# mLSTM chunk weights: the causal mask changes from a 0/1 multiply after the exponential to an additive bias before it, with constants and semaphores to match

A Trainium2 kernel in raw Bass, reviewed for correctness before it was run.

## The reference

~~~python
import jax, jax.numpy as jnp
from jax import lax
import numpy as np
D_MODEL = 1024
BATCH = 1
SEQ = 1024
DEPTH = 1
SB_HEADS = 8
SB_HEAD_DIM = 64
SB_WIDTH = SB_HEADS * SB_HEAD_DIM
Q_BLOCK = 128
ML_HEADS = 4
ML_HEAD_DIM = 128
ML_WIDTH = ML_HEADS * ML_HEAD_DIM
ML_CHUNK = 64
CONV_WIDTH = 4
N_BRANCH = 2
SPLIT_SIZES = (SB_WIDTH, SB_WIDTH, SB_WIDTH, SB_WIDTH,
               ML_WIDTH, ML_WIDTH, ML_WIDTH, ML_WIDTH, ML_WIDTH,
               ML_HEADS, ML_HEADS, D_MODEL, D_MODEL)
IN_COLS = 4 * SB_WIDTH + 5 * ML_WIDTH + 2 * ML_HEADS + N_BRANCH * D_MODEL
F_GATE_OFFSET = 4 * SB_WIDTH + 5 * ML_WIDTH + ML_HEADS
DEEPNORM_ALPHA = (2.0 * DEPTH) ** 0.25
DEEPNORM_BETA = (8.0 * DEPTH) ** -0.25
LN_EPS = 1e-5
kernel_name = "hybrid_stickbreak_mlstm_deepnorm_adaln"
def layer_norm(x, g, b):
    xf = x.astype(jnp.float32)
    mu = xf.mean(-1, keepdims=True)
    var = jnp.mean(jnp.square(xf - mu), -1, keepdims=True)
    return ((xf - mu) * lax.rsqrt(var + LN_EPS) * g + b).astype(x.dtype)
def causal_depthwise_conv(x, w, b):
    C = x.shape[-1]
    y = lax.conv_general_dilated(
        x, w[:, None, :].astype(x.dtype), window_strides=(1,),
        padding=[(CONV_WIDTH - 1, 0)], dimension_numbers=('NWC', 'WIO', 'NWC'),
        feature_group_count=C)
    return y + b
def to_heads(a, n_heads):
    B, S, W = a.shape
    return a.reshape(B, S, n_heads, W // n_heads).transpose(0, 2, 1, 3)
def from_heads(a):
    B, H, S, d = a.shape
    return a.transpose(0, 2, 1, 3).reshape(B, S, H * d)
def stick_breaking_attention(q, k, v):
    B, H, S, d = q.shape
    scale = d ** -0.5
    outs = []
    for blk in range(S // Q_BLOCK):
        q0 = blk * Q_BLOCK
        kend = q0 + Q_BLOCK
        qb = q[:, :, q0:kend]
        kb = k[:, :, :kend]
        vb = v[:, :, :kend]
        z = jnp.einsum('bhtd,bhsd->bhts', qb, kb).astype(jnp.float32) * scale
        t_idx = q0 + jnp.arange(Q_BLOCK)[:, None]
        s_idx = jnp.arange(kend)[None, :]
        causal = s_idx < t_idx
        log_beta = jax.nn.log_sigmoid(z)
        log_rem = jnp.where(causal, jax.nn.log_sigmoid(-z), 0.0)
        suffix = lax.cumsum(log_rem, axis=3, reverse=True) - log_rem
        attn = jnp.where(causal, jnp.exp(log_beta + suffix), 0.0)
        outs.append(jnp.einsum('bhts,bhsd->bhtd', attn.astype(vb.dtype), vb))
    return jnp.concatenate(outs, axis=2)
def mlstm_chunkwise(q, k, v, i_pre, log_f):
    B, H, S, dk = q.shape
    dv = v.shape[-1]
    L = ML_CHUNK
    NC = S // L
    q = q.astype(jnp.float32) * dk ** -0.5
    k = k.astype(jnp.float32)
    v = v.astype(jnp.float32)
    def to_chunks(a):
        return jnp.moveaxis(a.reshape(B, H, NC, L, *a.shape[3:]), 2, 0)
    xs = (to_chunks(q), to_chunks(k), to_chunks(v), to_chunks(i_pre), to_chunks(log_f))
    causal = jnp.tril(jnp.ones((L, L), dtype=bool))
    def step(carry, xs_c):
        C, n, m = carry
        qb, kb, vb, ib, fb = xs_c
        b = jnp.cumsum(fb, axis=-1)
        b_last = b[..., -1]
        D = jnp.where(causal, b[..., :, None] - b[..., None, :] + ib[..., None, :], -jnp.inf)
        inter = b + m[..., None]
        m_t = jnp.maximum(inter, D.max(-1))
        w_inter = jnp.exp(inter - m_t)
        s_mat = jnp.exp(D - m_t[..., None]) * jnp.einsum('bhtd,bhsd->bhts', qb, kb)
        num = (w_inter[..., None] * jnp.einsum('bhtd,bhde->bhte', qb, C)
               + jnp.einsum('bhts,bhse->bhte', s_mat, vb))
        den = w_inter * jnp.einsum('bhtd,bhd->bht', qb, n) + s_mat.sum(-1)
        h = num / jnp.maximum(jnp.abs(den), jnp.exp(-m_t))[..., None]
        g = b_last[..., None] - b + ib
        m_new = jnp.maximum(b_last + m, g.max(-1))
        decay = jnp.exp(b_last + m - m_new)
        wk = jnp.exp(g - m_new[..., None])
        C_new = decay[..., None, None] * C + jnp.einsum('bhs,bhsd,bhse->bhde', wk, kb, vb)
        n_new = decay[..., None] * n + jnp.einsum('bhs,bhsd->bhd', wk, kb)
        return (C_new, n_new, m_new), h
    init = (jnp.zeros((B, H, dk, dv), jnp.float32),
            jnp.zeros((B, H, dk), jnp.float32),
            jnp.zeros((B, H), jnp.float32))
    _, hs = lax.scan(step, init, xs)
    return jnp.moveaxis(hs, 0, 2).reshape(B, H, S, dv)
def head_norm(h, g):
    mu = h.mean(-1, keepdims=True)
    var = jnp.mean(jnp.square(h - mu), -1, keepdims=True)
    return from_heads((h - mu) * lax.rsqrt(var + LN_EPS)) * g
def hybrid_layer(x, c, w_ada, b_ada, w_in, b_in, conv_w, conv_b, ml_norm_g,
                 w_sb_proj, w_ml_proj, w_out, ln_g, ln_b):
    dtype = x.dtype
    mod = jax.nn.silu(c) @ w_ada + b_ada
    shift, scale, gate = jnp.split(mod, 3, axis=-1)
    h = x * (1.0 + scale[:, None, :]) + shift[:, None, :]
    proj = h @ w_in + b_in
    points = []
    acc = 0
    for size in SPLIT_SIZES[:-1]:
        acc += size
        points.append(acc)
    (sb_q, sb_k, sb_v, sb_z, ml_q, ml_k, ml_v, ml_o, ml_z,
     ml_i, ml_f, g_sb, g_ml) = jnp.split(proj, points, axis=-1)
    y_sb = stick_breaking_attention(to_heads(sb_q, SB_HEADS), to_heads(sb_k, SB_HEADS),
                                    to_heads(sb_v, SB_HEADS))
    y_sb = (from_heads(y_sb) * jax.nn.silu(sb_z)) @ w_sb_proj
    qk = jax.nn.silu(causal_depthwise_conv(jnp.concatenate([ml_q, ml_k], -1), conv_w, conv_b))
    mq, mk = jnp.split(qk, 2, axis=-1)
    i_pre = ml_i.astype(jnp.float32).transpose(0, 2, 1)
    log_f = jax.nn.log_sigmoid(ml_f.astype(jnp.float32)).transpose(0, 2, 1)
    hm = mlstm_chunkwise(to_heads(mq, ML_HEADS), to_heads(mk, ML_HEADS),
                         to_heads(ml_v, ML_HEADS), i_pre, log_f)
    hm = head_norm(hm, ml_norm_g).astype(dtype)
    y_ml = (hm * jax.nn.sigmoid(ml_o) * jax.nn.silu(ml_z)) @ w_ml_proj
    y = (jax.nn.sigmoid(g_sb) * y_sb + jax.nn.sigmoid(g_ml) * y_ml) @ w_out
    return layer_norm(DEEPNORM_ALPHA * x + (1.0 + gate[:, None, :]) * y, ln_g, ln_b)
def setup_inputs(seed: int = 0) -> dict:
    key = jax.random.key(seed)
    ks = jax.random.split(key, 14)
    D = D_MODEL
    nrm = lambda k, shape: jax.random.normal(k, shape, jnp.float32)
    x = nrm(ks[0], (BATCH, SEQ, D))
    c = nrm(ks[1], (BATCH, D))
    w_ada = nrm(ks[2], (DEPTH, D, 3 * D)) * (0.1 * D ** -0.5)
    b_ada = 0.01 * nrm(ks[3], (DEPTH, 3 * D))
    w_in = nrm(ks[4], (DEPTH, D, IN_COLS)) * D ** -0.5
    b_in = 0.02 * nrm(ks[5], (DEPTH, IN_COLS))
    b_in = b_in.at[:, F_GATE_OFFSET:F_GATE_OFFSET + ML_HEADS].add(
        jnp.linspace(3.0, 6.0, ML_HEADS, dtype=jnp.float32))
    conv_w = nrm(ks[6], (DEPTH, CONV_WIDTH, 2 * ML_WIDTH)) * CONV_WIDTH ** -0.5
    conv_b = 0.02 * nrm(ks[7], (DEPTH, 2 * ML_WIDTH))
    ml_norm_g = 1.0 + 0.02 * nrm(ks[8], (DEPTH, ML_WIDTH))
    w_sb_proj = nrm(ks[9], (DEPTH, SB_WIDTH, D)) * (SB_WIDTH ** -0.5 * DEEPNORM_BETA)
    w_ml_proj = nrm(ks[10], (DEPTH, ML_WIDTH, D)) * (ML_WIDTH ** -0.5 * DEEPNORM_BETA)
    w_out = nrm(ks[11], (DEPTH, D, D)) * (D ** -0.5 * DEEPNORM_BETA)
    ln_g = 1.0 + 0.02 * nrm(ks[12], (DEPTH, D))
    ln_b = 0.02 * nrm(ks[13], (DEPTH, D))
    return {"x": x, "c": c, "w_ada": w_ada, "b_ada": b_ada, "w_in": w_in, "b_in": b_in,
            "conv_w": conv_w, "conv_b": conv_b, "ml_norm_g": ml_norm_g,
            "w_sb_proj": w_sb_proj, "w_ml_proj": w_ml_proj, "w_out": w_out,
            "ln_g": ln_g, "ln_b": ln_b}
def reference(x, c, w_ada, b_ada, w_in, b_in, conv_w, conv_b, ml_norm_g,
              w_sb_proj, w_ml_proj, w_out, ln_g, ln_b):
    for l in range(DEPTH):
        x = hybrid_layer(x, c, w_ada[l], b_ada[l], w_in[l], b_in[l], conv_w[l], conv_b[l],
                         ml_norm_g[l], w_sb_proj[l], w_ml_proj[l], w_out[l], ln_g[l], ln_b[l])
    return x
_drawn_inputs = setup_inputs
def setup_inputs(seed=0):
    import zlib
    import numpy as np
    out = dict(_drawn_inputs(seed))
    spreads = {}
    factors = {'b_ada': 8.0, 'conv_b': 8.0, 'ml_norm_g': 8.0, 'ln_g': 2.89, 'ln_b': 2.747}
    for name, (base, spread) in spreads.items():
        noise = np.random.default_rng([zlib.crc32(name.encode()), seed]).standard_normal(out[name].shape)
        drawn = base * np.exp(spread * noise) if base else spread * noise
        out[name] = __import__('jax').numpy.asarray(drawn.astype(out[name].dtype))
    for name, factor in factors.items():
        out[name] = (out[name] * factor).astype(out[name].dtype)
    return out
~~~

## The kernel before

This version passed the check below.

Parts that the change does not touch are left out, as marked.

~~~python
from contextlib import ExitStack
import concourse.bass as bass
from concourse import mybir
ALU = mybir.AluOpType
ACT = mybir.ActivationFunctionType
F32 = mybir.dt.float32
F32R = mybir.dt.float32r
P = 128
D = 1024
S = 1024
KT = D // P
HALF = 512
W_SB = 512
W_ML = 512
NH = W_ML // P
NC = S // P
SB_SCALE = 64 ** -0.5
ML_SCALE = 128 ** -0.5
ALPHA = 2.0 ** 0.25
EPS = 1e-5
SOFT_CAP = 30.0
EXP_CAP = 2.0 ** 62
OFF_SB = [0, W_SB, 2 * W_SB, 3 * W_SB]
OFF_ML = [4 * W_SB + n * W_ML for n in range(5)]
OFF_IF = 4 * W_SB + 5 * W_ML
OFF_GSB = OFF_IF + 2 * NH
OFF_GML = OFF_GSB + D
ROW_B = 0
ROW_GSB = 36
ROW_GML = 44
ROW_CW = 52
ROW_CB = 84
ROW_NG = 92
ROW_ADA = 96
ROW_C = 120
JOB_MM = 3 * KT * 2
PRO_JOBS = 5
JOBS = ["mlk", "mlq", "mlv", "mlo", "mlz", "sbq", "sbk", "sbv", "sbz"]
JOBS_LAST = JOBS[:5] + ["gml0", "gsb0", "gsb1", "gsb2"]
NJ = len(JOBS)
GATE_0 = 3
J_GATES = PRO_JOBS + NH * NJ
J_MERGE = J_GATES + KT - GATE_0
J_OUT = J_MERGE + 3 * KT - 1
C_GATES, C_MERGE = 2 * J_GATES, 2 * J_MERGE
# ... lines 46 to 51 left out
SLOTS = [(tb, part) for tb in range(NC) for part in range(1 if tb < 4 else 2)]
NS = len(SLOTS)
# ... lines 54 to 69 left out
NCAP = caps(NS)
PRE = 48
ADA_FIRST = 3
# ... lines 73 to 97 left out
class Chain:
    def __init__(self, eng, semaphore):
        self.eng, self.semaphore, self.base, self.k, self.i, self.per = eng, semaphore, 0, 0, 0, 0
    def enter(self, i, per):
        self.i, self.per, self.k = i, per, 0
    def leave(self, rounds, where):
        assert self.k == self.per, (where, self.k, self.per)
        self.base, self.k, self.i, self.per = self.base + rounds * self.per, 0, 0, 0
    def mark(self, instruction):
        self.k += 1
        instruction.then_inc(self.semaphore, 1)
    def wait(self):
        self.eng.wait_ge(self.semaphore, self.i * self.per + (self.base + self.k))
    def __call__(self, instruction):
        self.mark(instruction)
        self.wait()
def build_kernel(nc, x, c, w_ada, b_ada, w_in, b_in, conv_w, conv_b, ml_norm_g, w_sb_proj, w_ml_proj, w_out,
                 ln_g, ln_b, out):
    ysb_dram = nc.dram_tensor("ysb_scratch", (NH, P, S), F32, kind="Internal").ap()
    bm_dram = nc.dram_tensor("bm_scratch", (NH, S), F32, kind="Internal").ap()
    yml_dram = nc.dram_tensor("yml_scratch", (NH, P, S), F32, kind="Internal").ap()
# ... lines 119 to 125 left out
    with ExitStack() as ctx:
        def sb(name, shape, dt=F32, to=None):
            return (to or ctx).enter_context(nc.sbuf_tensor(name, shape, dt))
        def sem(name):
            return ctx.enter_context(nc.semaphore(name))
        bank = [ctx.enter_context(nc.psum_tensor(f"bank{n}", [P, HALF], F32)) for n in range(8)]
        proj_ps, z_ps, y_ps, misc_ps = bank[0:2], bank[2:4], bank[4], bank[5:8]
        hH = sb("hH", [P, KT, S], F32R)
        hL = sb("hL", [P, KT, S], F32R)
        w_raw = sb("w_raw", [P, 3, 4, P])
        wH = sb("wH", [P, 3, 4, P], F32R)
        wL = sb("wL", [P, 3, 4, P], F32R)
        cols = sb("cols", [P, P])
        ncols = sb("ncols", [P, P])
        silu_c = sb("silu_c", [P, KT])
        r_bias = sb("r_bias", [P, 1])
        ident = sb("ident", [P, P])
        ones = sb("ones", [P, P])
        stat_out = sb("stat_out", [P, 2, 2, 6])
        small = sb("small", [P, 48])
        loop = ExitStack()
        lt = lambda name, shape, dt=F32: sb(name, shape, dt, loop)
        next_q, next_k = lt("next_q", [P, S]), lt("next_k", [P, S])
        next_v, next_g = lt("next_v", [P, S]), lt("next_g", [P, S])
        earlier = lt("earlier", [P, P])
        notbefore = lt("notbefore", [P, P])
        sel_all = lt("sel_all", [P, NH, P])
        tok = lt("tok", [P, NC, 4, NH])
        dec = lt("dec", [P, NC, NH])
        bm = lt("bm", [P, S])
        sig = lt("sig", [P, S])
        inner = ExitStack()
        it = lambda name, shape, dt=F32: sb(name, shape, dt, inner)
        qH, qL = it("qH", [P, S], F32R), it("qL", [P, S], F32R)
        kH, kL = it("kH", [P, S], F32R), it("kL", [P, S], F32R)
        v_tok = it("v_tok", [P, NC, P])
        g_cur = it("g_cur", [P, S])
        ez = [[it(f"ez{b}{h}", [P, HALF]) for h in range(2)] for b in range(2)]
        rem = [[it(f"rem{b}{h}", [P, HALF]) for h in range(2)] for b in range(2)]
        at_sb = [it(f"at{h}", [P, HALF]) for h in range(2)]
        y_stage = it("y_stage", [P, HALF])
        conv_in = it("conv_in", [P, 4 + S])
        m_q, m_k = it("m_q", [P, S]), it("m_k", [P, S])
        m_vraw = it("m_vraw", [P, S])
# ... lines 170 to 172 left out
        m_num = it("m_num", [P, NC, P + 1])
        m_w = it("m_w", [P, NC, P])
        m_state = it("m_state", [P, P + 1])
        m_s = it("m_s", [P, P])
# ... lines 177 to 221 left out
        w_in_s = [sem(f"weights_in{n}") for n in range(3)]
        consts = sem("consts_made")
        cols_done, c_exp, silu_done = sem("cols_done"), sem("c_exp"), sem("silu_done")
        ada_used, ada_done, mod_done = sem("ada_used"), sem("ada_done"), sem("mod_done")
# ... lines 226 to 230 left out
        filled = [sem(f"proj_filled{h}") for h in range(2)]
        drained = [sem(f"proj_drained{h}") for h in range(2)]
        m_filled = [sem(f"misc_filled{n}") for n in range(2)]
        m_drained = [sem(f"misc_drained{n}") for n in range(2)]
        bm_made, bm_out, bm_in = sem("bm_made"), sem("bm_out"), sem("bm_in")
        dec_filled, dec_drained = sem("dec_filled"), sem("dec_drained")
        sig_exp, sig_capped, sig_log, sig_done = sem("sig_exp"), sem("sig_capped"), sem("sig_log"), sem("sig_done")
        sig_used, g_made = sem("sig_used"), sem("g_made")
        o_capped, o_log, z_sum, m_gate_done = sem("o_capped"), sem("o_log"), sem("z_sum"), sem("m_gate_done")
        two = lambda name: [sem(f"{name}{h}") for h in range(2)]
        z_done, ex_done, ez_capped = two("z_done"), two("ex_done"), two("ez_capped")
        ln_done, rem_done = two("ln_done"), two("rem_done")
        scan_done, a_done = two("scan_done"), two("a_done")
        at_filled, at_out, pv_done = two("at_filled"), two("at_out"), two("pv_done")
        y_staged, y_stored = sem("y_staged"), sem("y_stored")
        pair_split, h_cols = sem("pair_split"), sem("h_cols_done")
        conv_acc, conv_done, conv_pad = sem("conv_acc"), sem("conv_done"), sem("conv_pad")
        conv_exp, conv_cap, conv_log, conv_sig = sem("conv_exp"), sem("conv_cap"), sem("conv_log"), sem("conv_sig")
        w_sum, w_exp, w_mask = sem("w_sum"), sem("w_exp"), sem("w_mask")
        state_zero = sem("state_zero")
        var_done, rstd_ln, rstd_exp = sem("var_done"), sem("rstd_ln"), sem("rstd_exp")
        hn_done, yml_stored = sem("hn_done"), sem("yml_stored")
        dve_step = sem("dve_step")
        y_in, yb_H, yb_L = [sem("y_in0"), sem("y_in1")], sem("yb_H"), sem("yb_L")
        raw_in, g_acc_step = [sem("gate_rows_in0"), sem("gate_rows_in1")], sem("g_acc_step")
        wo_in = [sem(f"w_out_in{n}") for n in range(7)]
        free = sem("loop_over")
        woH_done, woL_done = sem("woH_done"), sem("woL_done")
        g_capped, g_log, g_done = sem("gate_capped"), sem("gate_log"), sem("gate_sigmoid")
        yT_done, yH_done, yL_done, bc_in = sem("yT_done"), sem("yH_done"), sem("yL_done"), sem("broadcast_in")
        x_tile_in = [sem("x_tile_in0"), sem("x_tile_in1")]
        stored = [sem("stored0"), sem("stored1")]
        out_done, gate_done = sem("out_done"), sem("gate_done")
        nbias_done, normed = sem("mean_rstd_done"), sem("normed")
        block = ctx.enter_context(nc.Block())
        M_PRO, M_PER = [10, 9], [20, 20]
        F_V, F_MK, F_MV, F_CHUNK, F_HN = 0, 1, 2, 3, 19
# ... lines 268 to 281 left out
        GROUP = {"sbq": 0, "sbk": 1, "sbv": 2, "sbz": 3, "mlq": 4, "mlk": 5, "mlv": 6, "mlo": 7, "mlz": 8}
        H_NEXT, H_TAP, H_CB, H_NG, H_NEG = 9, {"q": 18, "k": 22}, {"q": 26, "k": 27}, 28, 32
# ... lines 284 to 287 left out
        def _(sp):
# ... lines 289 to 300 left out
            def load(slot, src, split):
                if split is not None:
                    sp.wait_ge(wL_done, split)
                sp.dma_start(w_raw[:, slot, :, 0:src.shape[2]], src).then_inc(w_in_s[slot], 16)
            def pro_load(g):
                n, q = divmod(g, 2)
                off, width = ([(OFF_IF, 2 * NH)] + [(o, P) for o in OFF_SB])[n]
                load(g % 3, w_in_v[:, 4 * q:4 * q + 4, off:off + width], g - 2 if g >= 3 else None)
            for g in range(3):
                pro_load(g)
# ... lines 311 to 334 left out
            def merge_loads(m, u, first):
                fixed = (lambda z: z) if isinstance(m, int) else sp.snap
                start = [fixed(m * P + OFF_GML), fixed(m * P)]
                for q, (src, n) in enumerate([(w_in_v[:, 0:4], 0), (w_in_v[:, 4:8], 0), (w_sbp_v, 1), (w_mlp_v, 1)]):
                    if first and q < 2:
                        continue
                    split = None if q == 2 and not first else fixed(merge_chunk(m, q) + ((q == 1) - 2))
                    load(merge_slot(u, q), src[:, :, bass.ds(start[n], P)], split)
            merge_loads(0, 0, True)
# ... lines 344 to 363 left out
                at_ = [fixed(r * 2 + q) for q in range(4)]
                done = [fixed(r * 2 + q + 1) for q in range(2)]
                for q in range(2):
                    sp.wait_ge(out_done, done[q])
                    sp.dma_start(out_v[:, bass.ds(at_[q], 1)], res[:, q:q + 1]).then_inc(stored[q], 16)
                    if not last:
                        sp.dma_start(x_in[:, q:q + 1], x_v[:, bass.ds(at_[2 + q], 1)]).then_inc(x_tile_in[q], 16)
            with sp.Fori(0, NC // 2 - 1) as r:
                pair(r, False)
            pair(NC // 2 - 1, True)
            for q in range(2):
                sp.wait_ge(stored[q], 16 * (NC // 2))
        @block.gpsimd
        def _(pool):
            g = nc.gpsimd
            g.memset(ident[:], 0.0).then_inc(consts, 1)
            g.memset(ones[:], 1.0).then_inc(consts, 1)
            g.memset(sel_all[:], 0.0).then_inc(consts, 1)
            pool.wait_ge(consts, 3)
            g.affine_select(out=ident[:], in_=ident[:], compare_op=ALU.not_equal, fill=1.0, base=0,
                            pattern=[[-1, P]], channel_multiplier=1).then_inc(consts, 1)
            g.affine_select(out=earlier[:], in_=ones[:], compare_op=ALU.is_gt, fill=0.0, base=0,
                            pattern=[[-1, P]], channel_multiplier=1).then_inc(consts, 1)
            g.affine_select(out=notbefore[:], in_=ones[:], compare_op=ALU.is_ge, fill=0.0, base=0,
                            pattern=[[1, P]], channel_multiplier=-1).then_inc(consts, 1)
            g.affine_select(out=sel_all[:], in_=sel_all[:], compare_op=ALU.not_equal, fill=1.0, base=0,
                            pattern=[[-1, NH], [0, P]], channel_multiplier=1).then_inc(consts, 1)
            pool.wait_ge(consts, 7)
            g.affine_select(out=sel_all[:], in_=sel_all[:], compare_op=ALU.not_equal, fill=1.0, base=-32,
                            pattern=[[-1, NH], [0, P]], channel_multiplier=1).then_inc(consts, 1)
            pool.dma_start(r_bias[0:2 * NH, :], b_in[0, OFF_IF:OFF_GSB].rearrange("(p a) -> p a", a=1))\
                .then_inc(bias_in, 16)
            pool.wait_ge(m_filled[0], KT + 1)
            pool.wait_ge(m_filled[1], KT)
            for z in (r_i, r_f, r_if):
                g.memset(z[:], 0.0).then_inc(rows_zero, 1)
            g.memset(r_one[:], 1.0).then_inc(rows_zero, 1)
            pool.wait_ge(rows_zero, 4)
            g.memset(r_one[:, 0:S:P], 0.0).then_inc(rows_zero, 1)
            pool.wait_ge(drained[1], 1)
            for q in range(4):
                pool.dma_start(r_f[32 * q:32 * q + NH, :], r_if[NH:2 * NH, :]).then_inc(rows_in, 16)
                pool.dma_start(r_i[32 * q:32 * q + NH, :], r_if[0:NH, :]).then_inc(rows_in, 16)
            pool.wait_ge(bm_made, 1)
            pool.dma_start(bm_dram[:, :], bm[0:NH, :]).then_inc(bm_out, 16)
            def weights_of(i, s):
                w = n_keys(s)
                for h in range(2):
                    e, r = ez[s % 2][h][:, 0:w], rem[s % 2][h][:, 0:w]
                    pool.wait_ge(scan_done[h], i * NS + s + 1)
                    g.tensor_tensor(e, e, r, ALU.mult).then_inc(a_done[h], 1)
            with pool.Fori(0, NH - 1) as i:
                for s in range(NS):
                    weights_of(i, s)
            for s in range(NS):
                weights_of(NH - 1, s)
            pool.wait_ge(free, 1)
            pool.wait_ge(y_stored, 16 * (2 * NH + 1))
            pool.wait_ge(yml_stored, 16 * (NH + 1))
            def load_y(n):
                if n >= 2:
                    pool.wait_ge(yb_L, n - 1)
                pool.dma_start(stage[:, n % 2], (ysb_dram if n < NH else yml_dram)[n % NH]).then_inc(y_in[n % 2], 16)
            def load_gate_rows(k):
                if k >= 2:
                    pool.wait_ge(g_acc_step, k - 1)
                pool.dma_start(raw[:, k % 2], w_ada_v[:, k, 2 * D:3 * D]).then_inc(raw_in[k % 2], 16)
            for n in range(NH):
                load_y(2 * n)
                load_y(2 * n + 1)
                load_gate_rows(2 * n)
                load_gate_rows(2 * n + 1)
            with pool.Fori(1, NC // 2) as r:
                for q in range(2):
                    pool.wait_ge(yH_done, r * 2 + q + 1)
                    g.tensor_tensor(yL[:, q], yT[:, :, bass.ds(r * 2 * P + q * P, P)], yH[:, q], ALU.subtract)\
                        .then_inc(yL_done, 1)
        @block.tensor
        def _(pe):
            t = nc.tensor
            def split_product(ps, lhs, rhs, k, kt, done=None):
                (aH, aL), (bH, bL) = lhs, rhs
                t.matmul(ps, aH, bH, start=k == 0, stop=False)
                t.matmul(ps, aH, bL, start=False, stop=False)
                return t.matmul(ps, aL, bH, start=False, stop=k == kt - 1)
            def project(i, lo, hi, base_job=None):
                for n in range(lo, hi):
                    j, r = divmod(n, JOB_MM)
                    half, r = divmod(r, JOB_MM // 2)
                    k, term = divmod(r, 3)
                    number = job(i, j) if base_job is None else base_job + j
                    first = chunk(i, 2 * j) if base_job is None else 2 * (base_job + j)
                    slot0 = (2 * PRO_JOBS + 2 * j if base_job is None else first) % 3
                    if half == 0 and term == 0 and k % 4 == 0:
                        pe.wait_ge(wL_done, first + (k // 4 + 1))
                    if r == 0:
                        pe.wait_ge(drained[half], number)
                    slot = (slot0 + k // 4) % 3
                    w = (wL if term == 2 else wH)[:, slot, k % 4]
                    a = (hL if term == 1 else hH)[:, k, halves(half)]
                    ins = t.matmul(proj_ps[half][:], w, a, start=(r == 0), stop=(r == JOB_MM // 2 - 1))
                    if r == JOB_MM // 2 - 1:
                        ins.then_inc(filled[half], 1)
                    elif half == 1 and r == 11:
                        ins.then_inc(w_first_used, 1)
            pe.wait_ge(consts, 4)
            pe.wait_ge(params_in, 16 * 7)
            t.transpose(misc_ps[0][:, 0:P], prm[:], ident[:]).then_inc(m_filled[0], 1)
            for f in range(2 * KT):
                half, d = divmod(f, KT)
                n = f % 2
                if d == 0:
                    pe.wait_ge(x_rows_in, 16 * NC)
                if f // 2 + (1 - n) > 0:
                    pe.wait_ge(m_drained[n], f // 2 + (1 - n))
                for q in range(4):
                    ins = t.transpose(misc_ps[n][:, q * P:(q + 1) * P], x_rows[:, 4 * half + q, d * P:(d + 1) * P],
                                      ident[:])
                ins.then_inc(m_filled[n], 1)
            for d in range(KT):
                if d == 0:
                    pe.wait_ge(ada_used, 2 * KT)
                for what in range(2):
                    col = what * KT + d
                    ins = t.matmul(z_ps[d >= ADA_FIRST][:, col:col + 1], a_acc[:, what, d * P:(d + 1) * P],
                                   ones[:, 0:1], start=True, stop=True)
                if d + 1 in (ADA_FIRST, KT):
                    ins.then_inc(ada_done, 1)
# ... lines 492 to 690 left out
        def _(act):
# ... lines 692 to 720 left out
            def bias_copy(dst, half, number, bias, rows=P):
                act.wait_ge(filled[half], number + 1)
                ps = (misc_ps if rows < P else proj_ps)[half]
                a.activation(dst, ps[0:rows, :], ACT.Identity, bias=bias, scale=1.0)\
                    .then_inc(drained[half], 1)
            def exp_into_sig(dst, half, number, bias, nbias, used=None):
                act.wait_ge(filled[half], number + 1)
                if used is not None:
# ... lines 729 to 879 left out
            def load_forget_row(i):
                row = bm_dram[i:i + 1, :] if isinstance(i, int) else bm_dram[bass.ds(i, 1), :]
                act.wait_ge(bm_out, 16)
                act.wait_ge(yml_stored, i * 16 + 16)
                act.dma_start(m_w[:].rearrange("p c t -> p (c t)"), row.broadcast_to((P, S))).then_inc(bm_in, 16)
            def place1(i, s):
                if s == 0:
                    load_forget_row(i)
                    token_major(i, F_V, v_tok)
            def place2(i, s):
                if s == 0:
                    conv_exps(i, 0)
                if s == 1:
                    conv_sigmoid(i, 0)
                    act.wait_ge(w_sum, i + 1)
                    a.activation(m_w[:], m_w[:], ACT.Exp).then_inc(w_exp, 1)
                if s == 3:
                    token_major(i, F_MV, m_vtok)
            def iteration(i, last):
# ... lines 899 to 939 left out
                dst = yml_dram[i] if isinstance(i, int) else yml_dram[bass.ds(i, 1)].rearrange("a p s -> (a p) s")
                act.dma_start(dst, m_w[:].rearrange("p a b -> p (a b)")).then_inc(yml_stored, 16)
            with act.Fori(0, NH - 1) as i:
                iteration(i, False)
# ... lines 944 to 1025 left out
        def _(dve):
# ... lines 1027 to 1031 left out
            link(v.tensor_scalar(cols[:, 0:4], cols[:, 0:4], SB_SCALE, None, ALU.mult))
            v.tensor_scalar(ncols[:], cols[:], -1.0, None, ALU.mult).then_inc(m_drained[0], 1)
            dve.wait_ge(m_drained[0], 1)
            dve.sem_inc(cols_done, 1)
# ... lines 1036 to 1040 left out
            def ada_rows(n):
# ... lines 1042 to 1044 left out
                if k == 0:
                    v.tensor_scalar(acc, a_raw[:, n % 4], silu_c[:, 0:1], None, ALU.mult).then_inc(ada_used, 1)
                else:
                    dve.wait_ge(ada_used, n - 1)
                    v.scalar_tensor_tensor(out=acc, in0=a_raw[:, n % 4], scalar=silu_c[:, k:k + 1], in1=acc,
                                           op0=ALU.mult, op1=ALU.add).then_inc(ada_used, 1)
            for n in range(2 * KT):
                if n < KT:
# ... lines 1053 to 1094 left out
            def row_logs():
                dve.wait_ge(f_ln, 2)
                link(v.tensor_scalar(r_e[:], r_e[:], -1.0, -SOFT_CAP, ALU.mult, ALU.max))
                link(v.tensor_tensor(r_f[:], r_f[:], r_e[:], ALU.min))
                v.tensor_tensor_scan(r_b[:], r_one[:], r_f[:], 0.0, ALU.mult, ALU.add).then_inc(dve_step, 1)
                link.k += 1
                link(v.tensor_tensor_scan(r_m[:], r_f[:], r_i[:], 0.0, ALU.add, ALU.max))
            def row_columns():
# ... lines 1103 to 1107 left out
                v.tensor_copy(r_q[r, 0:P], bm[r, 0:P]).then_inc(tok_done, 1)
                before = by(r_m[r, :])[:, 0:NC - 1, P - 1:P].to_broadcast((32, NC - 1, P))
                v.tensor_tensor(by(r_q[r, :])[:, 1:NC], by(bm[r, :])[:, 1:NC], before, ALU.add).then_inc(q_rows, 1)
                r = slice(64, 96)
                v.tensor_scalar(r_q[r, :], r_m[r, :], -1.0, None, ALU.mult).then_inc(q_rows, 1)
                r = slice(96, 128)
                ends = by(bm[r, :])[:, :, P - 1:P].to_broadcast((32, NC, P))
                v.tensor_tensor(by(r_q[r, :]), by(r_e[r, :]), ends, ALU.add).then_inc(q_rows, 1)
            for n in range(PRO_JOBS):
                for half in range(2):
# ... lines 1118 to 1141 left out
            dve.sem_inc(bm_made, 1)
            link.base, link.k = link.base + link.k, 0
            def head_columns(i, last):
                dve.wait_ge(drained[1], job(i, 0))
# ... lines 1146 to 1168 left out
                width = 9 if last else 18
                v.tensor_scalar(h_col[:, H_NEG:H_NEG + width], h_col[:, 0:width], -1.0, None, ALU.mult)\
                    .then_inc(h_cols, 1)
                v.memset(m_state[:], 0.0).then_inc(state_zero, 1)
# ... lines 1173 to 1178 left out
            def cap_odds(i, s):
                w = n_keys(s)
                for h in range(2):
# ... lines 1182 to 1184 left out
                    if before:
                        v.tensor_scalar(e[:, 0:before], e[:, 0:before], EXP_CAP, None, ALU.min)\
                            .then_inc(ez_capped[h], 1)
                    if diagonal(s):
                        v.scalar_tensor_tensor(out=e[:, before:w], in0=e[:, before:w], scalar=EXP_CAP,
                                               in1=earlier[:], op0=ALU.min, op1=ALU.mult).then_inc(ez_capped[h], 1)
            def stick_left(i, s):
                w = n_keys(s)
                for h in range(2):
# ... lines 1194 to 1198 left out
                    back = r[:, 0:w][:, ::-1]
                    v.tensor_tensor_scan(back, back, ones[:, 0:1].to_broadcast((P, w)), first, ALU.mult, ALU.min)\
                        .then_inc(scan_done[h], 1)
            def gate_y(i, tc):
# ... lines 1203 to 1206 left out
            def tasks(i, lo, hi, last):
                for what, n, half in events(lo, hi):
# ... lines 1209 to 1212 left out
                    if what == "o_cap":
                        for h in range(2):
                            dve.wait_ge(drained[h], job(i, 3) + 1)
                        v.tensor_scalar(m_gate[:], m_gate[:], EXP_CAP, None, ALU.min).then_inc(o_capped, 1)
                    elif what == "z_cap":
                        cap_sig(i * 2 + 1)
                    elif what == "z_sum":
                        dve.wait_ge(sig_log, i * 2 + 2)
                        dve.wait_ge(o_log, i + 1)
                        v.tensor_tensor(sig[:], sig[:], m_gate[:], ALU.add).then_inc(z_sum, 1)
                    elif what == "z_mul":
                        dve.wait_ge(drained[1], job(i, 4) + 1)
# ... lines 1225 to 1228 left out
            def cap_sig(use):
                dve.wait_ge(sig_exp, use * 2 + 2)
                v.tensor_scalar(sig[:], sig[:], EXP_CAP, None, ALU.min).then_inc(sig_capped, 1)
            def pair_gate(i):
                dve.wait_ge(sig_done, i * 2 + 1)
                v.tensor_tensor(g_cur[:], next_g[:], sig[:], ALU.mult).then_inc(sig_used, 1)
                dve.wait_ge(sig_used, i * 2 + 1)
            def conv_sum(i, k):
# ... lines 1237 to 1240 left out
                dve.wait_ge(drained[half], job(i, k // 2) + 1)
                link(v.tensor_scalar(dst, src(3), tap(3), h_col[:, H_CB[which]:H_CB[which] + 1], ALU.mult, ALU.add))
                for j in (2, 1):
                    link(v.scalar_tensor_tensor(out=dst, in0=src(j), scalar=tap(j), in1=dst, op0=ALU.mult,
                                                op1=ALU.add))
                v.scalar_tensor_tensor(out=dst, in0=src(0), scalar=tap(0), in1=dst, op0=ALU.mult, op1=ALU.add)\
                    .then_inc(conv_acc, 1)
            def conv_bound(i, k):
                dve.wait_ge(conv_exp, i * 2 + k + 1)
                v.tensor_scalar(conv_buffer(k), conv_buffer(k), EXP_CAP, None, ALU.min).then_inc(conv_cap, 1)
            def conv_silu(i, k):
                dst = (m_k, m_q)[k][:].rearrange("p (c t) -> p c t", t=P)
                dve.wait_ge(conv_sig, i * 2 + k + 1)
                v.scalar_tensor_tensor(out=dst, in0=conv_buffer(k), scalar=ML_SCALE if k else 1.0, in1=dst,
                                       op0=ALU.mult, op1=ALU.mult).then_inc(conv_done, 1)
            def chunk_weights(i):
                dve.wait_ge(bm_in, i * 16 + 16)
                u = h_tok[:, 0, :].unsqueeze(2).to_broadcast((P, NC, P))
                link(v.tensor_tensor(m_w[:], m_w[:], u, ALU.add))
                v.tensor_scalar(m_w[:], m_w[:], 0.0, None, ALU.min).then_inc(w_sum, 1)
            def mask_chunk_weights(i):
                dve.wait_ge(w_exp, i + 1)
                v.tensor_tensor(m_w[:], m_w[:], notbefore[:].unsqueeze(1).to_broadcast((P, NC, P)), ALU.mult)\
                    .then_inc(w_mask, 1)
            def weighted_keys(i):
                for n in range(2):
                    dve.wait_ge(m_filled[n], m_count(n, i, F_MK) + 1)
                    w = h_tok[:, 3, 4 * n:4 * n + 4].unsqueeze(2).to_broadcast((P, 4, P))
                    v.tensor_tensor(m_ktok[:, 4 * n:4 * n + 4], misc_ps[n][:].rearrange("p (a b) -> p a b", a=4), w,
                                    ALU.mult).then_inc(m_drained[n], 1)
            def chunk_scores(i, cc):
                dve.wait_ge(m_filled[0], m_count(0, i, F_CHUNK + 2 * cc) + 1)
                if cc == 0:
                    dve.wait_ge(w_mask, i + 1)
                v.tensor_tensor(m_s[:], misc_ps[0][:, 0:P], m_w[:, cc], ALU.mult).then_inc(m_drained[0], 1)
                dve.wait_ge(m_filled[1], m_count(1, i, F_CHUNK + 2 * cc) + 2)
                v.scalar_tensor_tensor(out=m_state[:], in0=m_state[:], scalar=h_dec[:, cc:cc + 1],
                                       in1=misc_ps[1][:, 0:P + 1], op0=ALU.mult, op1=ALU.add)\
                    .then_inc(m_drained[1], 1)
            def aggregate(cc):
                link.mark(v.bn_aggr(mv[:, cc], stat[:, cc]))
            def chunk_values(i, cc):
                dve.wait_ge(m_filled[0], m_count(0, i, F_CHUNK + 2 * cc) + 2)
                v.tensor_scalar(m_tmp[:], misc_ps[1][:, 2 * P:3 * P + 1], h_tok[:, 1, cc:cc + 1], None, ALU.mult)\
                    .then_inc(m_drained[1], 1)
                dve.wait_ge(m_drained[1], m_count(1, i, F_CHUNK + 2 * cc) + 2)
                v.tensor_tensor(m_num[:, cc], misc_ps[0][:, 2 * P:3 * P + 1], m_tmp[:], ALU.add)\
                    .then_inc(m_drained[0], 1)
                if cc:
                    aggregate(cc - 1)
                dve.wait_ge(m_drained[0], m_count(0, i, F_CHUNK + 2 * cc) + 2)
                link.mark(v.bn_stats(stat[:, cc], m_num[:, cc, 0:P]))
            def newton(y, var, tmp):
                link(v.tensor_tensor(tmp, y, y, ALU.mult))
                link(v.scalar_tensor_tensor(out=tmp, in0=var, scalar=EPS, in1=tmp, op0=ALU.add, op1=ALU.mult))
                link(v.tensor_scalar(tmp, tmp, -0.5, 1.5, ALU.mult, ALU.add))
                link(v.tensor_tensor(y, y, tmp, ALU.mult))
            def norm_head(i):
# ... lines 1299 to 1313 left out
            def gate_head(i):
                for n in range(2):
                    dve.wait_ge(m_gate_done, i + 1)
                    dve.wait_ge(m_filled[n], m_count(n, i, F_HN) + 1)
                    v.scalar_tensor_tensor(out=m_w[:, 4 * n:4 * n + 4].rearrange("p a b -> p (a b)"),
                                           in0=misc_ps[n][:], scalar=h_col[:, H_NG:H_NG + 1],
                                           in1=m_gate[:, halves(n)], op0=ALU.mult, op1=ALU.mult)\
# ... lines 1321 to 1340 left out
            def iteration(i, last):
                segs, end = segments()
                split_pair(i)
                cap_sig(i * 2)
                head_columns(i, last)
                tasks(i, -1, 24, last)
                conv_sum(i, 0)
                tasks(i, 24, PRE, last)
                for s in range(NS):
                    p0, p1, p2, p3 = segs[s]
                    place0(i, s)
                    cap_odds(i, s)
                    if s == 2:
                        conv_silu(i, 0)
                    if s == 3:
                        conv_bound(i, 1)
                    if s == 5:
                        gate_y(i, 0)
                    tasks(i, p0, p1, last)
                    stick_left(i, s)
                    if s == 2:
                        mask_chunk_weights(i)
                    if s == 3:
                        conv_silu(i, 1)
                    if s >= 4:
                        chunk_values(i, s - 4)
                    tasks(i, p1, p2, last)
                    place1(i, s)
                    place2(i, s)
                    tasks(i, p2, p3, last)
                norm_head(i)
                tasks(i, segs[-1][3], end, last)
                gate_y(i, 1)
                if last:
                    for g in range(C_GATES + 2, C_GATES + 5):
                        split_low(g % 3, g + 1)
                gate_head(i)
            per = 48
            with dve.Fori(0, NH - 1) as i:
                link.enter(i, per)
# ... lines 1381 to 1383 left out
            iteration(NH - 1, True)
            link.base, link.k = link.base + link.k, 0
            dve.sem_inc(free, 1)
            def cap_gate(n, job_number):
                z = gate_buffer(n) if isinstance(n, int) else sigm
                for half in range(2):
                    dve.wait_ge(drained[half], job_number + 1)
                v.tensor_scalar(z[:], z[:], EXP_CAP, None, ALU.min).then_inc(g_capped, 1)
            def gate_sum(k):
                dve.wait_ge(raw_in[k % 2], 16 * (k // 2 + 1))
                if k == 0:
                    v.tensor_scalar(g_acc[:], raw[:, 0], silu_c[:, 0:1], None, ALU.mult).then_inc(g_acc_step, 1)
                else:
                    v.scalar_tensor_tensor(out=g_acc[:], in0=raw[:, k % 2], scalar=silu_c[:, k:k + 1], in1=g_acc[:],
                                           op0=ALU.mult, op1=ALU.add).then_inc(g_acc_step, 1)
                dve.wait_ge(g_acc_step, k + 1)
            def branch_low(n):
# ... lines 1401 to 1418 left out
            def merge_tile(m, u, first, last):
# ... lines 1420 to 1438 left out
                for half in range(2):
# ... lines 1440 to 1444 left out
                    dve.wait_ge(drained[half], merge_job(m, 2) + 1)
                    v.tensor_tensor(row(half), row(half), m_prod[:], ALU.add).then_inc(yT_done, 1)
                    dve.wait_ge(yT_done, m * 2 + (half + 1))
                if not last:
# ... lines 1449 to 1468 left out
            for n in range(2):
                dve.wait_ge(m_filled[n], m_count(n, NH, 0) + 1)
                h = halves(n)
                v.scalar_tensor_tensor(out=gate1[:, h], in0=misc_ps[n][:], scalar=1.0, in1=gate1[:, h],
                                       op0=ALU.add, op1=ALU.add).then_inc(gate_done, 1)
            dve.wait_ge(gate_done, 2)
            def finish_tile(r, q):
                row = res[:, q]
                dve.wait_ge(normed, r * 2 + q + 1)
                link(v.tensor_tensor(row, row, lng[:], ALU.mult))
                v.tensor_tensor(row, row, lnb[:], ALU.add).then_inc(out_done, 1)
            def norm_tile(r, q, first, last):
                row = res[:, q]
                if not first:
                    dve.wait_ge(stored[q], r * 16)
                for part in ((0,), (1,)) if q and last else ((0, 1),):
# ... lines 1485 to 1493 left out
                    link(v.scalar_tensor_tensor(out=row[:, h], in0=x_in[:, q, h], scalar=ALPHA, in1=row[:, h],
                                                op0=ALU.mult, op1=ALU.add))
                    for half in part:
                        link.mark(v.bn_stats(stat_out[:, q, half], row[:, halves(half)]))
# ... lines 1498 to 1513 left out
            out_pair(0, True, False)
            link.base, link.k = link.base + link.k, 0
            with dve.Fori(1, NC // 2 - 1) as r:
                link.enter(r - 1, 16)
# ... lines 1518 to 1521 left out
_INS = ["x", "c", "w_ada", "b_ada", "w_in", "b_in", "conv_w", "conv_b", "ml_norm_g", "w_sb_proj", "w_ml_proj",
        "w_out", "ln_g", "ln_b"]
def kernel(**inputs):
# ... lines 1525 to 1529 left out
    for name in _INS:
        a = _np.ascontiguousarray(inputs[name])
        arrays[f"in_{name}"] = a
        args.append(nc.dram_tensor(f"in_{name}", a.shape, mybir.dt.from_np(a.dtype), kind="ExternalInput").ap())
    out = nc.dram_tensor("out_y", (1, S, D), F32, kind="ExternalOutput").ap()
# ... lines 1535 to 1538 left out
~~~

## The change

The causal mask on the within-chunk mLSTM weights used to be a separate VectorE pass over `m_w` after ScalarE's `Exp`. The new version builds a `[P, P]` constant `barred`, which is 0 where a key may be seen and -1e4 elsewhere. It adds that constant in the same `scalar_tensor_tensor` that clips the exponent at 0, so `Exp` itself gives 0 on barred places. This saves a 1024-column VectorE instruction per head, the `mask_chunk_weights` step and the `w_mask` semaphore.

~~~diff
--- before.py
+++ after.py
@@ -19,8 +19,9 @@
 ALPHA = 2.0 ** 0.25
 EPS = 1e-5
 SOFT_CAP = 30.0
 EXP_CAP = 2.0 ** 62
+BARRED = -1.0e4
 OFF_SB = [0, W_SB, 2 * W_SB, 3 * W_SB]
 OFF_ML = [4 * W_SB + n * W_ML for n in range(5)]
 OFF_IF = 4 * W_SB + 5 * W_ML
 OFF_GSB = OFF_IF + 2 * NH
@@ -147,9 +148,9 @@
         lt = lambda name, shape, dt=F32: sb(name, shape, dt, loop)
         next_q, next_k = lt("next_q", [P, S]), lt("next_k", [P, S])
         next_v, next_g = lt("next_v", [P, S]), lt("next_g", [P, S])
         earlier = lt("earlier", [P, P])
-        notbefore = lt("notbefore", [P, P])
+        barred = lt("barred", [P, P])
         sel_all = lt("sel_all", [P, NH, P])
         tok = lt("tok", [P, NC, 4, NH])
         dec = lt("dec", [P, NC, NH])
         bm = lt("bm", [P, S])
@@ -245,9 +246,9 @@
         y_staged, y_stored = sem("y_staged"), sem("y_stored")
         pair_split, h_cols = sem("pair_split"), sem("h_cols_done")
         conv_acc, conv_done, conv_pad = sem("conv_acc"), sem("conv_done"), sem("conv_pad")
         conv_exp, conv_cap, conv_log, conv_sig = sem("conv_exp"), sem("conv_cap"), sem("conv_log"), sem("conv_sig")
-        w_sum, w_exp, w_mask = sem("w_sum"), sem("w_exp"), sem("w_mask")
+        w_sum, w_exp = sem("w_sum"), sem("w_exp")
         state_zero = sem("state_zero")
         var_done, rstd_ln, rstd_exp = sem("var_done"), sem("rstd_ln"), sem("rstd_exp")
         hn_done, yml_stored = sem("hn_done"), sem("yml_stored")
         dve_step = sem("dve_step")
@@ -378,18 +379,19 @@
             g = nc.gpsimd
             g.memset(ident[:], 0.0).then_inc(consts, 1)
             g.memset(ones[:], 1.0).then_inc(consts, 1)
             g.memset(sel_all[:], 0.0).then_inc(consts, 1)
-            pool.wait_ge(consts, 3)
+            g.memset(barred[:], 0.0).then_inc(consts, 1)
+            pool.wait_ge(consts, 4)
             g.affine_select(out=ident[:], in_=ident[:], compare_op=ALU.not_equal, fill=1.0, base=0,
                             pattern=[[-1, P]], channel_multiplier=1).then_inc(consts, 1)
             g.affine_select(out=earlier[:], in_=ones[:], compare_op=ALU.is_gt, fill=0.0, base=0,
                             pattern=[[-1, P]], channel_multiplier=1).then_inc(consts, 1)
-            g.affine_select(out=notbefore[:], in_=ones[:], compare_op=ALU.is_ge, fill=0.0, base=0,
+            g.affine_select(out=barred[:], in_=barred[:], compare_op=ALU.is_ge, fill=BARRED, base=0,
                             pattern=[[1, P]], channel_multiplier=-1).then_inc(consts, 1)
             g.affine_select(out=sel_all[:], in_=sel_all[:], compare_op=ALU.not_equal, fill=1.0, base=0,
                             pattern=[[-1, NH], [0, P]], channel_multiplier=1).then_inc(consts, 1)
-            pool.wait_ge(consts, 7)
+            pool.wait_ge(consts, 8)
             g.affine_select(out=sel_all[:], in_=sel_all[:], compare_op=ALU.not_equal, fill=1.0, base=-32,
                             pattern=[[-1, NH], [0, P]], channel_multiplier=1).then_inc(consts, 1)
             pool.dma_start(r_bias[0:2 * NH, :], b_in[0, OFF_IF:OFF_GSB].rearrange("(p a) -> p a", a=1))\
                 .then_inc(bias_in, 16)
@@ -465,9 +467,9 @@
                     if r == JOB_MM // 2 - 1:
                         ins.then_inc(filled[half], 1)
                     elif half == 1 and r == 11:
                         ins.then_inc(w_first_used, 1)
-            pe.wait_ge(consts, 4)
+            pe.wait_ge(consts, 5)
             pe.wait_ge(params_in, 16 * 7)
             t.transpose(misc_ps[0][:, 0:P], prm[:], ident[:]).then_inc(m_filled[0], 1)
             for f in range(2 * KT):
                 half, d = divmod(f, KT)
@@ -1256,13 +1258,11 @@
             def chunk_weights(i):
                 dve.wait_ge(bm_in, i * 16 + 16)
                 u = h_tok[:, 0, :].unsqueeze(2).to_broadcast((P, NC, P))
                 link(v.tensor_tensor(m_w[:], m_w[:], u, ALU.add))
-                v.tensor_scalar(m_w[:], m_w[:], 0.0, None, ALU.min).then_inc(w_sum, 1)
-            def mask_chunk_weights(i):
-                dve.wait_ge(w_exp, i + 1)
-                v.tensor_tensor(m_w[:], m_w[:], notbefore[:].unsqueeze(1).to_broadcast((P, NC, P)), ALU.mult)\
-                    .then_inc(w_mask, 1)
+                v.scalar_tensor_tensor(out=m_w[:], in0=m_w[:], scalar=0.0,
+                                       in1=barred[:].unsqueeze(1).to_broadcast((P, NC, P)),
+                                       op0=ALU.min, op1=ALU.add).then_inc(w_sum, 1)
             def weighted_keys(i):
                 for n in range(2):
                     dve.wait_ge(m_filled[n], m_count(n, i, F_MK) + 1)
                     w = h_tok[:, 3, 4 * n:4 * n + 4].unsqueeze(2).to_broadcast((P, 4, P))
@@ -1270,9 +1270,9 @@
                                     ALU.mult).then_inc(m_drained[n], 1)
             def chunk_scores(i, cc):
                 dve.wait_ge(m_filled[0], m_count(0, i, F_CHUNK + 2 * cc) + 1)
                 if cc == 0:
-                    dve.wait_ge(w_mask, i + 1)
+                    dve.wait_ge(w_exp, i + 1)
                 v.tensor_tensor(m_s[:], misc_ps[0][:, 0:P], m_w[:, cc], ALU.mult).then_inc(m_drained[0], 1)
                 dve.wait_ge(m_filled[1], m_count(1, i, F_CHUNK + 2 * cc) + 2)
                 v.scalar_tensor_tensor(out=m_state[:], in0=m_state[:], scalar=h_dec[:, cc:cc + 1],
                                        in1=misc_ps[1][:, 0:P + 1], op0=ALU.mult, op1=ALU.add)\
@@ -1357,10 +1357,8 @@
                     if s == 5:
                         gate_y(i, 0)
                     tasks(i, p0, p1, last)
                     stick_left(i, s)
-                    if s == 2:
-                        mask_chunk_weights(i)
                     if s == 3:
                         conv_silu(i, 1)
                     if s >= 4:
                         chunk_values(i, s - 4)
~~~

## The check

The check is the build for the chip, then a run in the instruction-level simulator with its race detector on. The run must end, and the outputs must be finite and agree with the reference within bounds. The ways it can end:

A. it passes
B. a data race: two accesses to the same memory (SBUF, PSUM or DRAM) that nothing orders, a PSUM bank conflict among them
C. a semaphore race: a wait that different increments can meet, or an increment or clear that is not ordered with a wait and can change what the wait sees
D. deadlock or hang: instructions wait on each other for ever, whether the build finds the cycle, the simulator stops, or the run times out
E. NaN or inf turns up in an output or on the way
F. wrong values: finite, but they differ from the reference by more than the check allows
G. a read of memory that was never written or still holds another tile's data, or an access out of bounds
H. the build refuses the kernel: no space, an operand or instruction that the hardware rules do not allow, or a check of the builder such as low-precision accumulation
I. the chip stops the program with an error

## The review, before the run

**Counts on `consts`.** This carries the most risk, because one extra memset shifts every later value.
- Only Pool increments it. The four memsets give 1 to 4, and `pool.wait_ge(consts, 4)` covers all of them before any `affine_select` reads `ones`, `ident`, `sel_all` or `barred`.
- The selects then give `ident` 5, `earlier` 6, `barred` 7 and `sel_all` 8. `pool.wait_ge(consts, 8)` precedes the second `sel_all` select, which makes 9.
- TensorE's first transpose needs `ident`. Its wait moved from 4 to 5, which is exactly that select.
- No other wait on `consts` is visible. An unchanged wait for 8 in an omitted part would now pass before the last `sel_all` write, so this is the place that deserves the least trust.
- `sel_all` should not need such a wait. Pool issues the `rows_zero` memsets and the `rows_in` DMAs after it, and the row computations that precede any head selection depend on those.

**Constant `barred` to VectorE.** It is now read in `chunk_weights`, earlier in the iteration than `notbefore` was.
- It is written in the Pool prologue, before the `r_i`, `r_f` and `r_one` memsets and the row DMAs. VectorE's `row_logs` consumes those long before the head loop.
- `earlier`, the select just before it, is already read by `cap_odds` at the first diagonal slot under the same ordering.

**Mask geometry.** The select keeps the input where `-p + j >= 0`, as the old one did. The old form kept 1 and filled 0; the new one keeps 0 and fills -1e4. The kept region, j >= p with keys on partitions, is unchanged.

**`m_w` through one head.**
- The DMA fills `m_w`, and `dve.wait_ge(bm_in, i * 16 + 16)` guards the add.
- `link(...)` makes VectorE wait for that add before the in-place `scalar_tensor_tensor`, which increments `w_sum`.
- ScalarE waits for `w_sum` at i + 1 and runs `Exp` in place, incrementing `w_exp`.
- `chunk_scores` waits for `w_exp` at i + 1 when `cc == 0`. Later chunks follow on the same engine.
- `gate_head` overwrites `m_w` after those reads. The next load waits for `yml_stored`, so reuse is closed.

**Semaphore trips.** `w_sum` and `w_exp` each rise once per head, for three loop trips and one unrolled head, so i + 1 is exact. All visible uses of `w_mask` and `notbefore` are gone. `chunk_weights` still makes one `link` call and the removed function made none, so `per = 48` still holds.

**Deadlock.** VectorE formerly waited for `w_exp` at s == 2. It now waits for the same value later, at the first chunk score, where it used to wait for the mask. ScalarE produces it at s == 1 after `w_sum`, so no new cycle appears.

**Lost ordering.** The old wait also told VectorE that ScalarE had passed s == 1. The visible work in between carries its own waits: `conv_silu` on `conv_sig`, `conv_bound` on `conv_exp`, `weighted_keys` on `m_filled`. No PSUM access depended on the mask step.

**Operand rules.** `out` and `in0` are the same `[P, 8, 128]` pattern. `in1` uses the zero-step broadcast the old multiply used. `cap_odds` already combines an immediate scalar with `ALU.min` in this instruction. All operands are SBUF fp32 starting at partition 0. `barred` replaces a tensor of equal size.

**Numerics.** Allowed entries stay `min(x, 0) + 0`, bit for bit up to the sign of zero. Barred entries are at most -10000, and fp32 exp reaches zero near -104, so `Exp` returns 0 there. The Trainium skill's page "ScalarE: Activation LUTs" gives 0 for exp at -inf and describes clamping outside the table's range. The bias is finite, so no inf minus inf or zero times inf can arise, and `m_s` stays finite.

Chances: A 86%, B 5%, C 2%, D 1%, E 1%, F 2%, G 1%, H 2%, I 0%.

Forecast: A

## The result

The version passed the check. It also gave the right result on a Trainium2 chip.

## An earlier try

An earlier version of this change failed with a data race:

~~~text
RaceCondition: Single-core race (core 0)
WRITE(sel_all) without proper synchronization with prior op READ(sel_all) which is Pool instruction #11, but this WRITE is only synchronized with Pool instructions through #7.
Prior Instruction I-523 :  PL TensorScalarAffineSelect out=[dt.float32@barred_set:[[128, 128], [1, 128]]] in=[R[Pool_val_-971227136_524], dt.float32@sel_all_set:[[512, 128], [1, 128]]] base=0 pattern=[[1, 128]] channel_multiplier=-1 compare_op=AluOpType.is_ge fill_value=nan  update:S[consts_made]++1
Current Instruction I-526 :  PL TensorScalarAffineSelect out=[dt.float32@sel_all_set:[[512, 128], [1, 512]]] in=[R[Pool_val_1065353216_527], dt.float32@sel_all_set:[[512, 128], [1, 512]]] base=0 pattern=[[-1, 4], [0, 128]] channel_multiplier=1 compare_op=AluOpType.not_equal fill_value=nan  update:S[consts_made]++1
~~~

From that version to this one:

~~~diff
--- before.py
+++ after.py
@@ -374,28 +374,29 @@
             pair(NC // 2 - 1, True)
             for q in range(2):
                 sp.wait_ge(stored[q], 16 * (NC // 2))
         @block.gpsimd
         def _(pool):
             g = nc.gpsimd
             g.memset(ident[:], 0.0).then_inc(consts, 1)
             g.memset(ones[:], 1.0).then_inc(consts, 1)
             g.memset(sel_all[:], 0.0).then_inc(consts, 1)
-            pool.wait_ge(consts, 3)
+            g.memset(barred[:], 0.0).then_inc(consts, 1)
+            pool.wait_ge(consts, 4)
             g.affine_select(out=ident[:], in_=ident[:], compare_op=ALU.not_equal, fill=1.0, base=0,
                             pattern=[[-1, P]], channel_multiplier=1).then_inc(consts, 1)
             g.affine_select(out=earlier[:], in_=ones[:], compare_op=ALU.is_gt, fill=0.0, base=0,
                             pattern=[[-1, P]], channel_multiplier=1).then_inc(consts, 1)
-            g.affine_select(out=barred[:], in_=sel_all[:, 0, :], compare_op=ALU.is_ge, fill=BARRED, base=0,
+            g.affine_select(out=barred[:], in_=barred[:], compare_op=ALU.is_ge, fill=BARRED, base=0,
                             pattern=[[1, P]], channel_multiplier=-1).then_inc(consts, 1)
             g.affine_select(out=sel_all[:], in_=sel_all[:], compare_op=ALU.not_equal, fill=1.0, base=0,
                             pattern=[[-1, NH], [0, P]], channel_multiplier=1).then_inc(consts, 1)
-            pool.wait_ge(consts, 7)
+            pool.wait_ge(consts, 8)
             g.affine_select(out=sel_all[:], in_=sel_all[:], compare_op=ALU.not_equal, fill=1.0, base=-32,
                             pattern=[[-1, NH], [0, P]], channel_multiplier=1).then_inc(consts, 1)
             pool.dma_start(r_bias[0:2 * NH, :], b_in[0, OFF_IF:OFF_GSB].rearrange("(p a) -> p a", a=1))\
                 .then_inc(bias_in, 16)
             pool.wait_ge(m_filled[0], KT + 1)
             pool.wait_ge(m_filled[1], KT)
             for z in (r_i, r_f, r_if):
                 g.memset(z[:], 0.0).then_inc(rows_zero, 1)
             g.memset(r_one[:], 1.0).then_inc(rows_zero, 1)
@@ -461,19 +462,19 @@
                         pe.wait_ge(drained[half], number)
                     slot = (slot0 + k // 4) % 3
                     w = (wL if term == 2 else wH)[:, slot, k % 4]
                     a = (hL if term == 1 else hH)[:, k, halves(half)]
                     ins = t.matmul(proj_ps[half][:], w, a, start=(r == 0), stop=(r == JOB_MM // 2 - 1))
                     if r == JOB_MM // 2 - 1:
                         ins.then_inc(filled[half], 1)
                     elif half == 1 and r == 11:
                         ins.then_inc(w_first_used, 1)
-            pe.wait_ge(consts, 4)
+            pe.wait_ge(consts, 5)
             pe.wait_ge(params_in, 16 * 7)
             t.transpose(misc_ps[0][:, 0:P], prm[:], ident[:]).then_inc(m_filled[0], 1)
             for f in range(2 * KT):
                 half, d = divmod(f, KT)
                 n = f % 2
                 if d == 0:
                     pe.wait_ge(x_rows_in, 16 * NC)
                 if f // 2 + (1 - n) > 0:
                     pe.wait_ge(m_drained[n], f // 2 + (1 - n))
~~~

## Why

**Selects between the two Pool waits.** The earlier try decides this place. It had no memset of `barred`; its select read `in_=sel_all[:, 0, :]` as a source of zeros. The next select then wrote `sel_all` in place. Both stood between `pool.wait_ge(consts, 3)` and `pool.wait_ge(consts, 7)`, so no wait separated the read from the write.

The race detector refused it: the write "is only synchronized with Pool instructions through #7", while the reader was "Pool instruction #11". Queue order on Pool did not count as synchronization.

The present version clears the tile first, with `g.memset(barred[:], 0.0).then_inc(consts, 1)`, and selects from `in_=barred[:]`. Of the four selects between the waits, three work in place on `ident`, `barred` and `sel_all`. The fourth reads `ones`, which nothing there writes, and writes `earlier`. No tile written by one is touched by another.

**The shifted counts.** The extra memset moves each later value up by one: memsets 1 to 4, `ident` 5, `earlier` 6, `barred` 7, first `sel_all` select 8. All three visible waits moved with it, to 4, 8 and 5.
- A Pool wait left at 3 would let the `barred` select start without its own memset being covered.
- A Pool wait left at 7 would leave the first `sel_all` select uncovered before the second one.
- TensorE's wait left at 4 would be met by the memsets alone, before `ident` has its diagonal.

Each would be an unordered access; none of the three was run.

**`barred` from Pool to VectorE.** A printed chain orders it.
- `pool.wait_ge(consts, 8)` covers the `barred` select.
- Pool later issues the `bm_dram` copy, which raises `bm_out`.
- ScalarE runs `act.wait_ge(bm_out, 16)` and then starts the load that raises `bm_in`.
- VectorE runs `dve.wait_ge(bm_in, i * 16 + 16)` before it reads `barred`.

**`m_w` within a head.** `link(...)` holds VectorE until its own add is complete, and the clip then raises `w_sum`. ScalarE waits `act.wait_ge(w_sum, i + 1)` before the in-place `Exp`, which raises `w_exp`. `chunk_scores` now waits `dve.wait_ge(w_exp, i + 1)`. Three loop trips and the unrolled head give four increments against waits for 1 to 4. Had that wait vanished together with the mask step, `chunk_scores` would have carried no wait for `Exp` itself, and any order left would have been indirect (not run).

**Numerics.** `op0=ALU.min, op1=ALU.add` clips first, so a barred exponent is at most -10000 however large the raw sum is. That is far below where an fp32 exponential becomes zero. Allowed places add 0 and keep their value. A modest constant such as -30 would have leaked weights of up to about 1e-13 (not run).

**What stays open.** The earlier try shows that the detector refuses the unordered read and write, not that its values would have been wrong. Each select reads and writes the same partitions, so each Pool core handles only its own share. Nor was the saving of one VectorE pass per head timed in what is shown.

## On a chip

A simulator run does not by itself prove what the chip returns for `Exp` near -10000; the skill page "ScalarE: Activation LUTs" gives 0 for negative infinity and says out-of-range inputs are clamped. The right result on a Trainium2 chip closes this for the inputs that were run, as far as the comparison of outputs can tell. It does not cover other inputs, and it says nothing of the speed.

## The review in hindsight

The forecast was right. The steps that decided it were the recount of `consts` to 4, 5 and 8, and the `w_sum` to `w_exp` chain with one increment per head.

There is one real gap. The review said that the wait for 4 "covers all of them before any `affine_select` reads" its source, which settles the memsets against the selects. It did not ask whether the four selects conflict with each other between the waits for 4 and 8. The earlier try failed exactly there. The operands answer the question: each of those four selects has its own output tile, and none reads a tile that another of them writes.

For `barred` to VectorE it argued through the row computations, whose waits are only partly printed. The chain through `bm_out` and `bm_in` was fully in view and stronger.

## What to carry to other kernels

When a change adds an increment to a counting semaphore, recount every wait on it, on every engine. Between two waits on one Pool queue, list the tiles that each instruction reads and writes: the detector refuses an unordered write after read even when both are Pool instructions in program order. Borrowing another tile as a source of zeros creates such a pair when that tile is written again before the next wait; a tile cleared for its own use avoids that pair, but the instruction that reads it must still wait for the clear. When a step is removed, see that the wait it carried still stands before the next reader or writer of the same data.
